# Tick offsets of the differential-attention output tail (sum-of-squares scaling, split and store of each query tile)

A Trainium2 kernel in Tile, reviewed for correctness before it was run.

## The reference

~~~python
import math
import jax, jax.numpy as jnp
from jax import lax
import numpy as np
D_MODEL = 1024
BATCH = 1
SEQ = 2048
DEPTH = 1
HEAD_DIM = 64
SB_HEADS = (D_MODEL // 2) // HEAD_DIM
DIFF_HEADS = (D_MODEL // 2) // (2 * HEAD_DIM)
SB_WIDTH = SB_HEADS * HEAD_DIM
DIFF_WIDTH = DIFF_HEADS * 2 * HEAD_DIM
MIX_WIDTH = SB_WIDTH + DIFF_WIDTH
IN_WIDTH = 3 * MIX_WIDTH
D_FF = -(-8 * D_MODEL // (3 * 256)) * 256
Q_BLOCK = 128
ROPE_THETA = 10000.0
NORM_EPS = 1e-6
SUBLN_EPS = 1e-5
kernel_name = "hybrid_stickbreak_diffattn_swiglu"
def rmsnorm(x, g, eps=NORM_EPS):
    xf = x.astype(jnp.float32)
    y = xf * lax.rsqrt(jnp.mean(xf * xf, axis=-1, keepdims=True) + eps) * g.astype(jnp.float32)
    return y.astype(x.dtype)
def rope(x, pos):
    half = HEAD_DIM // 2
    inv_freq = ROPE_THETA ** (-jnp.arange(half, dtype=jnp.float32) / half)
    ang = pos.astype(jnp.float32)[:, None] * inv_freq[None, :]
    cos, sin = jnp.cos(ang), jnp.sin(ang)
    xf = x.astype(jnp.float32)
    x1, x2 = xf[..., :half], xf[..., half:]
    return jnp.concatenate([x1 * cos - x2 * sin, x1 * sin + x2 * cos], axis=-1).astype(x.dtype)
def stick_breaking_attention(q, k, v):
    S = q.shape[2]
    scale = HEAD_DIM ** -0.5
    outs = []
    for start in range(0, S, Q_BLOCK):
        end = start + Q_BLOCK
        z = jnp.einsum('bhqd,bhkd->bhqk', q[:, :, start:end], k[:, :, :end]).astype(jnp.float32) * scale
        past = jnp.arange(end)[None, :] < jnp.arange(start, end)[:, None]
        log_beta = jax.nn.log_sigmoid(z)
        log_1m = jnp.where(past, jax.nn.log_sigmoid(-z), 0.0)
        acc = lax.cumsum(log_1m, axis=3, reverse=True) - log_1m
        w = jnp.where(past, jnp.exp(log_beta + acc), 0.0)
        outs.append(jnp.einsum('bhqk,bhkd->bhqd', w.astype(v.dtype), v[:, :, :end]))
    return jnp.concatenate(outs, axis=2)
def differential_attention(q, k, v, lam):
    S = q.shape[3]
    scale = HEAD_DIM ** -0.5
    outs = []
    for start in range(0, S, Q_BLOCK):
        end = start + Q_BLOCK
        s = jnp.einsum('bhcqd,bhckd->bhcqk', q[:, :, :, start:end], k[:, :, :, :end]).astype(jnp.float32) * scale
        causal = jnp.arange(end)[None, :] <= jnp.arange(start, end)[:, None]
        p = jax.nn.softmax(jnp.where(causal, s, -jnp.inf), axis=-1)
        a = p[:, :, 0] - lam * p[:, :, 1]
        outs.append(jnp.einsum('bhqk,bhkd->bhqd', a.astype(v.dtype), v[:, :, :end]))
    return jnp.concatenate(outs, axis=2)
def setup_inputs(seed: int = 0) -> dict:
    key = jax.random.key(seed)
    ks = jax.random.split(key, 16)
    f32 = jnp.float32
    nrm = lambda k, shape, s: jax.random.normal(k, shape, f32) * s
    return {
        "x": nrm(ks[0], (BATCH, SEQ, D_MODEL), 1.0),
        "attn_norm_g": 1.0 + nrm(ks[1], (DEPTH, D_MODEL), 0.02),
        "w_in": nrm(ks[2], (DEPTH, D_MODEL, IN_WIDTH), D_MODEL ** -0.5),
        "diff_q_norm_g": 1.0 + nrm(ks[3], (DEPTH, HEAD_DIM), 0.02),
        "diff_k_norm_g": 1.0 + nrm(ks[4], (DEPTH, HEAD_DIM), 0.02),
        "lambda_q1": nrm(ks[5], (DEPTH, HEAD_DIM), 0.1),
        "lambda_k1": nrm(ks[6], (DEPTH, HEAD_DIM), 0.1),
        "lambda_q2": nrm(ks[7], (DEPTH, HEAD_DIM), 0.1),
        "lambda_k2": nrm(ks[8], (DEPTH, HEAD_DIM), 0.1),
        "diff_subln_g": 1.0 + nrm(ks[9], (DEPTH, 2 * HEAD_DIM), 0.02),
        "w_o": nrm(ks[10], (DEPTH, MIX_WIDTH, D_MODEL), MIX_WIDTH ** -0.5),
        "ffn_norm_g": 1.0 + nrm(ks[11], (DEPTH, D_MODEL), 0.02),
        "w_gate": nrm(ks[12], (DEPTH, D_MODEL, D_FF), D_MODEL ** -0.5),
        "w_up": nrm(ks[13], (DEPTH, D_MODEL, D_FF), D_MODEL ** -0.5),
        "w_down": nrm(ks[14], (DEPTH, D_FF, D_MODEL), D_FF ** -0.5),
    }
def reference(x, attn_norm_g, w_in, diff_q_norm_g, diff_k_norm_g, lambda_q1, lambda_k1,
              lambda_q2, lambda_k2, diff_subln_g, w_o, ffn_norm_g, w_gate, w_up, w_down):
    B, S, _ = x.shape
    pos = jnp.arange(S, dtype=jnp.int32)
    for layer in range(DEPTH):
        lambda_init = 0.8 - 0.6 * math.exp(-0.3 * layer)
        h = rmsnorm(x, attn_norm_g[layer])
        proj = h @ w_in[layer]
        sb_q, sb_k, sb_v, d_q, d_k, d_v = jnp.split(
            proj, [SB_WIDTH, 2 * SB_WIDTH, 3 * SB_WIDTH,
                   3 * SB_WIDTH + DIFF_WIDTH, 3 * SB_WIDTH + 2 * DIFF_WIDTH], axis=-1)
        to_heads = lambda t: t.reshape(B, S, SB_HEADS, HEAD_DIM).transpose(0, 2, 1, 3)
        sb_out = stick_breaking_attention(to_heads(sb_q), to_heads(sb_k), to_heads(sb_v))
        sb_out = sb_out.transpose(0, 2, 1, 3).reshape(B, S, SB_WIDTH)
        to_pair = lambda t: t.reshape(B, S, DIFF_HEADS, 2, HEAD_DIM).transpose(0, 2, 3, 1, 4)
        dq = rope(rmsnorm(to_pair(d_q), diff_q_norm_g[layer]), pos)
        dk = rope(rmsnorm(to_pair(d_k), diff_k_norm_g[layer]), pos)
        dv = d_v.reshape(B, S, DIFF_HEADS, 2 * HEAD_DIM).transpose(0, 2, 1, 3)
        lam = (jnp.exp(jnp.sum(lambda_q1[layer].astype(jnp.float32) * lambda_k1[layer].astype(jnp.float32)))
               - jnp.exp(jnp.sum(lambda_q2[layer].astype(jnp.float32) * lambda_k2[layer].astype(jnp.float32)))
               + lambda_init)
        d_out = differential_attention(dq, dk, dv, lam)
        d_out = rmsnorm(d_out, diff_subln_g[layer], SUBLN_EPS) * (1.0 - lambda_init)
        d_out = d_out.transpose(0, 2, 1, 3).reshape(B, S, DIFF_WIDTH)
        mix = jnp.concatenate([sb_out, d_out.astype(sb_out.dtype)], axis=-1)
        x = x + mix @ w_o[layer]
        h2 = rmsnorm(x, ffn_norm_g[layer])
        x = x + (jax.nn.silu(h2 @ w_gate[layer]) * (h2 @ w_up[layer])) @ w_down[layer]
    return x
_drawn_inputs = setup_inputs
def setup_inputs(seed=0):
    import zlib
    import numpy as np
    out = dict(_drawn_inputs(seed))
    spreads = {}
    factors = {'diff_q_norm_g': 4.333,
     'diff_k_norm_g': 5.493,
     'lambda_q1': 8.0,
     'lambda_k2': 2.981,
     'diff_subln_g': 5.082,
     'ffn_norm_g': 4.516}
    for name, (base, spread) in spreads.items():
        noise = np.random.default_rng([zlib.crc32(name.encode()), seed]).standard_normal(out[name].shape)
        drawn = base * np.exp(spread * noise) if base else spread * noise
        out[name] = __import__('jax').numpy.asarray(drawn.astype(out[name].dtype))
    for name, factor in factors.items():
        out[name] = (out[name] * factor).astype(out[name].dtype)
    return out
~~~

## The kernel before

This version passed the check below.

Parts that the change does not touch are left out, as marked.

~~~python
from contextlib import ExitStack
import concourse.bass as bass
import concourse.tile as tile
from concourse import mybir
from concourse._compat import with_exitstack
F32 = mybir.dt.float32
F16 = mybir.dt.float16
BF16 = mybir.dt.bfloat16
I32 = mybir.dt.int32
AF = mybir.ActivationFunctionType
ALU = mybir.AluOpType
AX = mybir.AxisListType
PSUM = bass.MemoryType.PSUM
S = 2048
D = 1024
KB = D // 128
NT = S // 128
HT = NT // 2
NC = S // 512
DFF = 2816
FB = DFF // 128
SBP = 4
NG = 8
OUT_SC = 2.0 ** -16
LAMBDA_INIT = 0.2
NORM_EPS = 1e-6
SUBLN_EPS = 1e-5
# ... lines 28 to 55 left out
):
# ... lines 57 to 68 left out
    const = ctx.enter_context(tc.tile_pool(name="const", bufs=1))
    sm = ctx.enter_context(tc.tile_pool(name="sm", bufs=1))
    clock = Ticks()
    def small(name, n=1, bufs=4, dt=F32):
        return sm.tile([128, n], dt, tag=name, name=name, bufs=bufs)
# ... lines 74 to 94 left out
    class Split:
        def __init__(self, raw, hi, lo, isw):
            self.a = raw, hi, lo, isw
        def peak(self):
            self.mx = small("wmx", dt=BF16, bufs=3)
# ... lines 100 to 117 left out
        def high(self):
            raw, hi, _, _ = self.a
            nc.scalar.activation(hi, raw, AF.Copy, scale=self.sw)
        def low(self):
            raw, hi, lo, _ = self.a
            nc.vector.scalar_tensor_tensor(lo, raw, self.sw, hi, ALU.mult, ALU.subtract)
    pe = [0]
    def mm(ps, lhsT, rhs, start, stop):
# ... lines 126 to 146 left out
    def transpose_split(hn, hi, lo, i, ps_pool, tag, ident):
        t = (ps_pool(tag, KB * 128).rearrange("p (k n) -> p k n", k=KB) if callable(ps_pool)
             else ps_pool.tile([128, KB, 128], F32, tag=tag, name="tT"))
        for k in range(KB):
            nc.tensor.transpose(t[:, k, :], hn[:, k * 128:(k + 1) * 128], ident)
        ts = slice(i * 128, (i + 1) * 128)
        nc.scalar.copy(hi[:, :, ts], t)
        big(nc.vector.tensor_sub, lo[:, :, ts], t, hi[:, :, ts])
    ones_b = const.tile([128, 128], BF16, name="ones_b")
    mhalf = const.tile([128, 16], F32, name="mhalf")
    rrow = const.tile([128, NG], F32, name="rrow")
# ... lines 158 to 160 left out
    hT_p = hT_x.enter_context(tc.tile_pool(name="hT", bufs=1, side="right"))
    kctx = ExitStack()
    wsp = ctx.enter_context(tc.tile_pool(name="wsp", bufs=6))
    wrp = ctx.enter_context(tc.tile_pool(name="wrp", bufs=1))
    qp = kctx.enter_context(tc.tile_pool(name="qp", bufs=4))
    iso = const.tile([128, 1], F32, name="iso")
    res, wos = {}, []
    def raw_tile():
        return wrp.tile([128, D], F32, tag="raw", name="raw")
    with ExitStack() as actx:
        ac = actx.enter_context(tc.tile_pool(name="ac", bufs=1))
        OWN = (3,)
        kp = actx.enter_context(tc.tile_pool(name="kp", bufs=8 - len(OWN)))
        vp = actx.enter_context(tc.tile_pool(name="vp", bufs=8 - len(OWN)))
        onp = actx.enter_context(tc.tile_pool(name="onp", bufs=2))
        mxp = actx.enter_context(tc.tile_pool(name="mxp", bufs=2))
        rgp = actx.enter_context(tc.tile_pool(name="rgp", bufs=1))
        psp = actx.enter_context(tc.tile_pool(name="psp", bufs=1, space=PSUM))
        psum = psp.tile([128, 8 * 512], F32, name="psum")
# ... lines 180 to 194 left out
        ident = onp.tile([128, 128], F32, tag="on", name="ident")
        nc.sync.dma_start(out=ident, in_=ident_in)
        h_hi = hT_p.tile([128, KB, S], F16, name="h_hi")
        h_lo = hT_p.tile([128, KB, S], F16, name="h_lo")
        sh = ac.tile([128, 1], F32, name="sh")
        ish = ac.tile([128, 1], F32, name="ish")
        ident_b = ac.tile([128, 128], BF16, name="ident_b")
        mask_b = ac.tile([128, 128], BF16, name="mask_b")
        mask_p = ac.tile([128, 2, 64], BF16, name="mask_p")
        nlam = ac.tile([128, 1], F32, name="nlam")
        lnk = ac.tile([128, 1], F32, name="lnk")
        qkg = ac.tile([128, 2, 64], F32, name="qkg")
        ds_sc = ac.tile([128, 1], F32, name="ds_sc")
        nds_sc = ac.tile([128, 1], F32, name="nds_sc")
        gsc = ac.tile([128, NG, 6], F32, name="gsc")
        class Ring:
            def __init__(self, name, n, shape, dt, pool=rgp):
                self.all = [pool.tile(shape, dt, tag=f"{name}{i}", name=name) for i in range(n)]
# ... lines 213 to 223 left out
        mop = more_x.enter_context(tc.tile_pool(name="mop", bufs=1))
# ... lines 225 to 229 left out
        def settle():
            if not pools:
# ... lines 232 to 236 left out
                for name, bufs in (("csp", 1), ("stp", 2), ("rtp", 1)):
                    pools[name] = actx.enter_context(tc.tile_pool(name=name, bufs=bufs))
# ... lines 239 to 263 left out
        def constants():
# ... lines 265 to 267 left out
            for i in range(2):
                nc.vector.tensor_mul(lam_t[:, 2 * i, :], lam_t[:, 2 * i, :],
                                     lam_t[:, 2 * i + 1, :])
                nc.vector.reduce_sum(lam_s[:, i:i + 1], lam_t[:, 2 * i, :], axis=AX.X)
            clock.at(1, lambda: nc.scalar.activation(lam_s, lam_s, AF.Exp), "hi")
            clock.at(2, lambda: lambdas(lam_s))
            for h in range(4):
                nc.vector.tensor_scalar(rrow[:, SBP + h:SBP + h + 1], subg,
                                        (1.0 - LAMBDA_INIT) * 2.0 ** -11, None, ALU.mult)
        def lambdas(lam_s):
            kap = small("kap", bufs=1)
            vt = nc.vector.tensor_scalar
            chain.extend([
# ... lines 281 to 287 left out
                lambda: nc.vector.reciprocal(kap, kap),
                lambda: clock.at(1, lambda: nc.scalar.activation(lnk, kap, AF.Ln), "hi")])
            qk_sc = small("qk_sc", 6, bufs=1)
            steps = [norm_scale(qkg[:, j, :], qk_sc[:, j:j + 1], qk_sc[:, 2 + j:3 + j], 10,
# ... lines 292 to 301 left out
        END, DONE = "end", "done"
        def prep(g, t, raw=None):
# ... lines 304 to 313 left out
            w2 = wsp.tile([128, 2, KB, 128], F16, tag="ws", name="ws")
            sp = Split(raw, flat(w2[:, 0]), flat(w2[:, 1]), cs_t[g][:, t:t + 1])
            def finish():
                flush()
                clock.at(0, sp.high, "hi")
                clock.at(1, low)
            def low():
# ... lines 321 to 393 left out
        def wo_split(kk):
            raw = wo_load(kk)
            if kk < 6:
                w = wsp.tile([128, 2, KB, 128], F16, tag="ws", name="ws")
                w = w.rearrange("p u k c -> p u (k c)")
            else:
                w = qp.tile([128, 2, 2, 512], F16, tag="q", name="q")
# ... lines 401 to 404 left out
            def low():
                nc.vector.scalar_tensor_tensor(w[:, 1], raw, sc, w[:, 0], ALU.mult, ALU.subtract)
                wos.append(w)
                prepared()
            clock.at(2, high, "hi")
            clock.at(3, low)
        def weights(g):
            while len(wsl.get(g, ())) < 3:
                if totals:
                    yield from bank_totals()
                else:
                    yield END
        def halved(ps, hi, lo):
            nc.scalar.activation(hi, ps, AF.Copy, scale=OUT_SC)
            nc.vector.scalar_tensor_tensor(lo, ps, OUT_SC, hi, ALU.mult, ALU.subtract)
        def by_parity(k):
            return k.rearrange("p (r n) -> p r n", r=2)
        def project_sb(c, g):
            cs = slice(c * 512, (c + 1) * 512)
            q = qp.tile([128, 2, 2, 512], F16, tag="q", name="q")[:, 0]
            k = kp.tile([128, 2, 512], F16, tag="k", name="k")
            v = vp.tile([128, 4, 2, 128], F16, tag="v", name="v")
# ... lines 427 to 460 left out
        def project_diff(c, g):
            q = qp.tile([128, 2, 2, 512], F16, tag="q", name="q")
            k = kp.tile([128, 2, 512], F16, tag="k", name="k")
            v = vp.tile([128, 4, 2, 128], F16, tag="v", name="v")
# ... lines 465 to 473 left out
            st = pools["stp"].tile([128, 2, 4, 2, 64], F32, tag="st", name="st")
# ... lines 475 to 507 left out
            def squares():
                r["cs"] = pools["csp"].tile([128, 2, 4, 32], F32, tag="cs", name="cs")
# ... lines 510 to 512 left out
                r["rt"] = pools["rtp"].tile([128, 1024], F32, tag="rt", name="rt")
# ... lines 514 to 566 left out
                    clock.at(1, begin)
                    return
                roping[0] = True
                squares()
                clock.at(1, rstd)
                clock.at(3, lambda: normalise(0))
                clock.at(3, lambda: normalise(1))
                clock.at(4, lambda: rotate(0))
                clock.at(5, lambda: rotate(1))
                clock.at(7, high)
                clock.at(8, low)
                clock.at(8, finish)
            clock.at(2, begin)
        def project(c, g):
            return (project_sb if g < SBP else project_diff)(c, g)
        def store_mix(g, t0, n, st):
            nc.sync.dma_start(out=mix_d[g, :, :, t0:t0 + n], in_=st[:, :, 0:n])
        gps = []
        def units_sb(g):
            for s in range(NT // 2):
                ctx_s = {}
                for c in range(s // 2, -1, -1):
                    step = {}
                    for a in range(2):
                        yield unit_sb(g, s, c, a, ctx_s, step)
        def unit_sb(g, s, c, a, cx, step):
            cd, o = s // 2, (s % 2) * 256
            diag = c == cd
            KW = (o + 256 if diag else 512) // 128
            PA = 64 * KW
            P = PA - 64 if diag and a == 0 else PA
            W = 2 * P
            u = {}
            def scores():
                need(g, cd)
                q, k = qkv[g][cd][0], qkv[g][c][1]
                z = u["z"] = place("z", 1024).rearrange("p (h n) -> p h n", h=2)
                qs = slice(o + a * 128, o + a * 128 + 128)
                zs = [z[:, h, 0:W].rearrange("p (r n) -> p r n", r=2) for h in range(2)]
                for j, (x, y) in enumerate(((0, 0), (0, 1), (1, 0))):
                    pe[0] -= W
                    for h in range(2):
                        hs = slice(h * 64, h * 64 + 64)
                        mm(zs[h], q[hs, x, qs], by_parity(k[hs, y])[:, :, 0:P], j == 0,
                           j == 2 and not diag)
                if diag:
                    for h in range(2):
                        mm(zs[h][:, :, P - 64:P], ident_b, mask_p, False, True)
            def main():
                z, sc = u["z"], scl[g]
                if not gps:
                    gps.extend((pps.take(), pps.take()))
                if a == 0:
                    gps.reverse()
                if g == SBP - 1 and s == 0:
                    retire()
                gp = gps[0].rearrange("p (a h n) -> p a h n", a=2, h=2)[:, a]
                bt = pps.take()
                be = bt[:, 0:2 * W].rearrange("p (h n) -> p h n", h=2)
                nc.scalar.activation(be, z[:, :, 0:W], AF.Sigmoid, scale=sc[:, 0:1])
                nc.scalar.activation(gp[:, :, 0:P], z[:, :, 0:P], AF.Sigmoid, scale=sc[:, 1:2])
                nc.scalar.activation(z[:, :, P:W], z[:, :, P:W], AF.Sigmoid, scale=sc[:, 1:2])
                for h in range(2):
                    ga = gp[:, h, 0:P][:, ::-1]
                    nc.vector.tensor_tensor_scan(
                        ga, ga, z[:, h, P:W][:, ::-1],
                        2.0 ** 14 if diag else cx[a][:, h, 0:1], ALU.mult, ALU.mult)
                nc.vector.tensor_mul(be[:, :, 0:P], be[:, :, 0:P], z[:, :, P:W])
                clock.run("low")
                if diag:
                    nc.vector.memset(gp[:, :, P:P + 1], 2.0 ** 14)
                else:
                    nc.vector.tensor_reduce(gp[:, :, P], cx[a][:, :, 0:1], axis=AX.X, op=ALU.max)
                cx[a] = gp
                b4 = be.rearrange("p h (r n) -> p h r n", r=2)
                nc.gpsimd.tensor_mul(b4, b4, gp[:, :, 1:P + 1].rearrange(
                    "p h (r n) -> p h r n", r=1).to_broadcast([128, 2, 2, P]))
                b3 = be.rearrange("p h (r n) -> p (h r) n", r=2)
                def pairs(w):
                    return w[:, 0:256 * KW].rearrange("p (b n) -> p b n", b=4)
                def turned(w, y):
                    if a == 0:
                        step[y] = wts.take()
                    nc.sync.dma_start_transpose(out=blocks(y)[:, 0:2 * KW, a, :],
                                                in_=w[:, 0:256 * KW])
                def high():
                    wh = u["wh"] = whs.take()
                    if P < PA:
                        nc.gpsimd.memset(pairs(wh)[:, :, P:PA], 0.0)
                    nc.scalar.copy(pairs(wh)[:, :, 0:P], b3)
                    turned(wh, 0)
                def low():
                    wl = whs.take()
                    if P < PA:
                        nc.vector.memset(pairs(wl)[:, :, P:PA], 0.0)
                    nc.vector.tensor_sub(pairs(wl)[:, :, 0:P], b3, pairs(u["wh"])[:, :, 0:P])
                    turned(wl, 1)
                    whs.give(u["wh"])
                    whs.give(wl)
                    pps.give(bt)
                clock.at(2, high, "hi")
                clock.at(3, low, "low")
                if a == 1:
                    clock.at(6 if g < SBP - 1 else 5, values, "")
            def blocks(y):
                return flat(step[y]).rearrange("p (b a q) -> p b a q", a=2, q=128)
            def values():
                if diag:
                    cx["acc"] = place("av", 256)
                acc, v = cx["acc"], qkv[g][c][2]
                for kb in range(KW):
                    vb = kb % (PA // 128) * 2 + kb // (PA // 128)
                    for j, (x, y) in enumerate(((0, 0), (0, 1), (1, 0))):
                        pe[0] -= 256
                        for h in range(2):
                            hs = slice(h * 64, h * 64 + 64)
                            mm(acc[hs, :], v[:, vb, x, hs],
                               blocks(y)[:, h * KW + kb].rearrange("p a q -> p (a q)"),
                               diag and kb == 0 and j == 0, c == 0 and kb == KW - 1 and j == 2)
                for y in range(2):
                    wts.give(step[y])
                if c == 0:
                    clock.at(2, store, "")
            def store():
                st = mxp.tile([128, 2, 256], F16, tag="mx", name="mxs")
                nc.scalar.activation(st[:, 0, :], cx["acc"], AF.Copy, scale=2.0 ** -14)
                nc.vector.scalar_tensor_tensor(st[:, 1, :], cx["acc"], 2.0 ** -14, st[:, 0, :],
                                               ALU.mult, ALU.subtract)
                clock.at(1, lambda: store_mix(g, s * 256, 256, st))
            return scores, None, main, W, 3 * W + 384 * KW + (256 if diag else 0)
        def units_diff(g):
            for i in range(NT):
                L = (i + 1) * 128
                cx = {"p": {}, "chunks": [(b, min(L, b + 1024)) for b in range(0, L, 1024)]}
                for m in (1, 0):
                    for j in range(len(cx["chunks"])):
                        yield unit_diff(g, i, m, j, cx)
        def unit_diff(g, i, m, j, cx):
            L = (i + 1) * 128
            chunks = cx["chunks"]
            b, e = chunks[j]
            n = len(chunks)
            u = {}
            def scores():
                need(g, i // 4)
                q = qkv[g][i // 4][0]
                iq = slice((i % 4) * 128, (i % 4 + 1) * 128)
                z = u["z"] = place("z", 1024)
                for o in range(b, e, 512):
                    W = min(512, e - o)
                    k = qkv[g][o // 512][1]
                    last = o + W == L
                    zz = z[:, o - b:o - b + W]
                    for y in range(2):
                        mm(zz, q[:, y, m, iq], k[:, m, 0:W], y == 0, y == 1 and not last)
                    if last:
                        mm(z[:, L - 128 - b:L - b], ident_b, mask_b, False, True)
            def front():
                if m == 1 and j == 0:
                    cx["mx"] = small("mx", 6, bufs=3)
                    cx["nb"] = small("nb", 2, bufs=3)
                    cx["su"] = small("su", 6, bufs=3)
                    cx["cf"] = small("cf", 4, bufs=8)
                mx = cx["mx"]
                jj = 2 * j + m
                big(nc.vector.reduce_max, mx[:, jj:jj + 1], u["z"][:, 0:e - b], axis=AX.X)
                if j > 0:
                    nc.vector.tensor_reduce(mx[:, 4 + m:5 + m], mx[:, m:4:2], axis=AX.X,
                                            op=ALU.max)
            def main():
                mx, nb, su = cx["mx"], cx["nb"], cx["su"]
                jj = 2 * j + m
                if j == 0:
                    top = mx[:, m:m + 1] if n == 1 else mx[:, 4 + m:5 + m]
                    nc.scalar.activation(nb[:, m:m + 1], top, AF.Identity, scale=nds_sc, bias=lnk)
                while gps:
                    pps.give(gps.pop())
                cx["t", m, j] = pps.take()
                pt = cx["t", m, j][:, 0:e - b]
                nc.scalar.activation(pt, u["z"][:, 0:e - b], AF.Exp, scale=ds_sc,
                                     bias=nb[:, m:m + 1], accum_out=su[:, jj:jj + 1])
                cx["p"][m, j] = pt
                if m == 0 and j == n - 1:
                    clock.at(1, coefs, "ev")
                    for jc in range(n - 1, -1, -1):
                        clock.at(2 + n - jc, lambda jc=jc: mix(jc))
                        clock.at(3 + n - jc, lambda jc=jc: high(jc), "hi")
                        clock.at(4 + n - jc, lambda jc=jc: low(jc))
                    clock.at(7 + n, values, "mid")
                    clock.at(8 + n, copy, "")
                    clock.at(9 + n, power)
                    clock.at(10 + n, store_high, "hi")
                    clock.at(11 + n, store, "")
            def coefs():
                su, cf = cx["su"], cx["cf"]
                steps = []
                su0, su1 = su[:, 0:1], su[:, 1:2]
                if n == 2:
                    steps.append(lambda: nc.vector.tensor_reduce(
                        su[:, 4:6], su[:, 0:4].rearrange("p (j m) -> p m j", m=2), axis=AX.X,
                        op=ALU.add))
                    su0, su1 = su[:, 4:5], su[:, 5:6]
                steps += [lambda: nc.vector.reciprocal(cf[:, 0:1], su1),
                          lambda: nc.vector.tensor_scalar(cf[:, 1:2], cf[:, 0:1], su0, nlam,
                                                          ALU.mult, ALU.mult)]
                def eps():
                    nc.gpsimd.tensor_scalar(cf[:, 2:3], su0, su0, scl[g][:, 2:3],
                                            ALU.mult, ALU.mult)
                clock.at(1, eps, "hi")
                chain.extend(steps)
            def mix(jc):
                flush()
                p0, p1 = cx["p"][0, jc], cx["p"][1, jc]
                big(nc.vector.scalar_tensor_tensor, p0, p1, cx["cf"][:, 1:2], p0, ALU.mult, ALU.add)
                pps.give(cx["t", 1, jc])
            def high(jc):
                p0 = cx["p"][0, jc]
                w = p0.shape[-1]
                cx["th", jc] = whs.take()
                wh = cx["wh", jc] = cx["th", jc][:, 0:w]
                nc.scalar.copy(wh, p0)
                cx["wt", jc] = [transposed(wh, w)]
            def low(jc):
                p0, wh = cx["p"][0, jc], cx["wh", jc]
                w = p0.shape[-1]
                tl = whs.take()
                wl = tl[:, 0:w]
                big(nc.vector.tensor_sub, wl, p0, wh)
                cx["wt", jc].append(transposed(wl, w))
                for ring, t in ((whs, cx["th", jc]), (whs, tl), (pps, cx["t", 0, jc])):
                    ring.give(t)
            def values():
                acc = cx["acc"] = place("av1", 128)
                for jc in range(n - 1, -1, -1):
                    b0, e0 = chunks[jc]
                    w, wt = e0 - b0, cx["wt", jc]
                    for r in range(0, w, 128):
                        kg = (b0 + r) // 128
                        v = qkv[g][kg // 4][2]
                        vh, vl = v[:, kg % 4, 0, :], v[:, kg % 4, 1, :]
                        ah, al = (t[:, r:r + 128] for t in wt)
                        mm(acc, ah, vh, jc == n - 1 and r == 0, False)
                        mm(acc, ah, vl, False, False)
                        mm(acc, al, vh, False, jc == 0 and r + 128 == w)
                    halves_free.extend(wt)
            def copy():
                on = cx["on"] = onp.tile([128, 128], F32, tag="on", name="on")
                nc.scalar.copy(on, cx["acc"])
                ss = cx["ss"] = small("oss", bufs=4)
                nc.scalar.activation(cx["acc"], cx["acc"], AF.Square, accum_out=ss)
            def power():
                ss = cx["ss"]
                nc.gpsimd.tensor_scalar(ss, ss, 2.0 ** -22 / 128, cx["cf"][:, 2:3], ALU.mult,
                                        ALU.add)
                rsqrt(ss, ss)
            def store_high():
                on, ss = cx["on"], cx["ss"]
                st = mxp.tile([128, 2, 256], F16, tag="mx", name="mxs")
                cx["oh"] = st.rearrange("p a (u d) -> p a u d", u=2)
                nc.scalar.activation(cx["oh"][:, 0, 0, :], on, AF.Copy, scale=ss)
            def store():
                on, ss = cx["on"], cx["ss"]
                oh, st = cx["oh"][:, 0], cx["oh"][:, 1]
                nc.vector.scalar_tensor_tensor(oh[:, 1, :], on, ss, oh[:, 0, :], ALU.mult,
                                               ALU.subtract)
                nc.sync.dma_start_transpose(out=st, in_=oh.rearrange("p u d -> p (u d)"))
                clock.at(1, lambda: store_mix(g, i * 128, 128, st))
            return scores, front, main, (e - b) + (0.35 * L if m == 0 and j == n - 1 else 0), (
                2 * (e - b) + (3 * L if m == 0 and j == n - 1 else 0))
        def own(g):
            return (2, 3) if g < SBP else OWN
        def other(g):
            return () if g + 1 == NG else tuple(range(4 - len(own(g + 1))))
        def filler(g):
            if g == 0:
                prepare(1)
            for c in own(g):
                yield from project(c, g)
            if g + 2 < NG:
                prepare(g + 2)
            if g == NG - 2:
                enqueue(*[lambda kk=kk: wo_peak(kk) for kk in range(NG)], wo_total,
                        *[lambda kk=kk: wo_split(kk) for kk in range(3)])
            for c in other(g):
                yield from project(c, g + 1)
            if g == NG - 1:
                hT_x.close()
                yield from output_sb()
        late = [False]
        def output_sb():
            rp = res["x"] = ExitStack()
            acc_p = rp.enter_context(tc.tile_pool(name="acc", bufs=1, side="right"))
            accs = res["acc"] = [acc_p.tile([128, HT, D], F32, tag=n, name=n)
                                 for n in ("acc_a", "acc_b")]
            enqueue(*[lambda kk=kk: wo_split(kk) for kk in range(3, 6)])
            mts = {}
            def load(i):
                if i % 2 == 0:
                    mt = mts[i // 2] = pools["stp"].tile([128, SBP, 2, 256], F16, tag="st", name="mt")
                    for u in range(2):
                        nc.sync.dma_start(
                            out=mt[:, :, u, :],
                            in_=mix_d[0:SBP, :, u, i * 128:i * 128 + 256].rearrange(
                                "g p t -> p g t"))
                nc.sync.dma_start(out=accs[i // HT][:, i % HT, :], in_=xr[i])
            load(0)
            load(1)
            for i in range(NT):
                while staged[0] and i + 2 < NT:
                    yield END
                if i + 2 < NT:
                    load(i + 2)
                while len(wos) < SBP:
                    yield from bank_totals()
                    yield END
                ms = slice((i % 2) * 128, (i % 2 + 1) * 128)
                mt = mts[i // 2]
                for n in range(4):
                    ns = slice(n * 256, (n + 1) * 256)
                    ps = pj_tile("po")
                    for kk in range(SBP):
                        mm3(ps, mt[:, kk, 0, ms], mt[:, kk, 1, ms], wos[kk][:, 0, ns],
                            wos[kk][:, 1, ns], kk == 0, kk == SBP - 1)
                    row = accs[i // HT][:, i % HT, ns]
                    add = (row, ps, iso, row, ALU.mult, ALU.add)
                    clock.at(1, lambda add=add: nc.vector.scalar_tensor_tensor(*add), "mid")
                    yield END
                if late[0] or i == NT - 1:
                    if late[0] is not None:
                        enqueue(*[lambda kk=kk: wo_split(kk) for kk in range(6, NG)])
                    late[0] = None
        fills = {}
        def need(g, c):
            while c not in qkv[g]:
                next(fills[g], None)
                tick()
        def tick():
            clock.run("ev")
            clock.run("")
            clock.run("mid")
            clock.run(None)
            clock.step()
        g1 = flat(wts.free[-1]).bitcast(F32)
        xts = {}
        def load_x(i):
            xts[i] = pps.take()
            nc.sync.dma_start(out=xts[i][:, 0:D], in_=xr[i])
        nc.sync.dma_start(out=g1, in_=attn_norm_g.to_broadcast([128, D]))
        load_x(0)
        first = []
        for t in range(3):
            load_x(t + 1)
            q = qp.tile([128, 2, 2, 512], F16, tag="q", name="raw0")
            first.append(prep(0, t, q.rearrange("p u m n -> p (u m n)").bitcast(F32)))
        run_steps(norm_scale(g1, ish, sh, 9))
        def both():
            yield from project(0, 0)
            yield from project(1, 0)
        early, more = both(), None
        hns = {}
        def norm_in(i):
            pt, rs = hns.pop(i)
            xt, hn = xts.pop(i), pt[:, 0:D]
            big(nc.vector.scalar_tensor_tensor, hn, xt[:, 0:D], rs, g1, ALU.mult, ALU.mult)
            pps.give(xt)
            def turn_in():
                transpose_split(hn, h_hi, h_lo, i, place, "z", ident)
                pps.give(pt)
            clock.at(1, turn_in)
        for i in range(NT + 2):
            if i < NT:
                clock.at(1, lambda i=i: norm_in(i))
                if 0 <= i < 0 + 3:
                    sp, finish = first[i - 0]
                    clock.at(1, sp.peak)
                    clock.at(2, lambda sp=sp, finish=finish: total(sp, finish))
            clock.run("ev")
            for kind in ("mid", ""):
                clock.run(kind)
            if i < NT:
                hn = pps.take()
                hns[i] = hn, norm_rstd(xts[i][:, 0:D], hn[:, 0:D])
                if 3 < i + 3 < NT:
# ... lines 950 to 968 left out
        PROJ = 3 * KB * 512 * 3
# ... lines 970 to 1035 left out
    HC = D // 2
    ORDER = (1, 2, 6, 5, 7, 4, 3)
    t_p = ctx.enter_context(tc.tile_pool(name="tp", bufs=1, side="right"))
    tq = {k: t_p.tile([128, 2, KB // 2, HC], F16, tag=f"t{k}", name=f"t{k}") for k in ORDER}
    fst = t_p.tile([128, FB // 2, 8], F32, tag="fst", name="fst")
    sh2 = t_p.tile([128, 1], F32, tag="sh2", name="sh2")
    ish2 = t_p.tile([128, 1], F32, tag="ish2", name="ish2")
    spare = accs[1].rearrange("p i d -> p (i d)")
    raws = [spare[:, c:c + 2 * D].rearrange("p (k c) -> p k c", k=KB) for c in (0, 4 * D)]
    J = FB // 2
    def tiny(name, n=1, bufs=1, dt=F32):
        return t_p.tile([128, n], dt, tag=name, name=name, bufs=bufs)
    class Pair:
# ... lines 1049 to 1054 left out
        def tile(self, n):
            self.w[n] = wsp.tile([128, 2, KB, 128], F16, tag="ws", name="fs")
            return self.w[n]
        def peak(self, m):
# ... lines 1059 to 1061 left out
            sq = self.tile(m).rearrange("p m k c -> p (m k c)").bitcast(BF16)
# ... lines 1063 to 1106 left out
        def split(self, n):
            k = ORDER[n]
            w = self.w[n] if n in self.w else self.tile(n)
# ... lines 1110 to 1131 left out
    pw_p = ctx.enter_context(tc.tile_pool(name="pw", bufs=7, space=PSUM))
    pm_p = ctx.enter_context(tc.tile_pool(name="pm", bufs=1, space=PSUM))
    def work():
        return pw_p.tile([128, 512], F32, tag="pw", name="pw")
    def pm():
        return pm_p.tile([128, 512], F32, tag="pm", name="pm")
    res["s1"] = t_p.tile([128, 2, KB // 2, 128], F32, tag="s1", name="s1")
# ... lines 1139 to 1157 left out
    def run_all():
        for kind in ("hi", "acc", "lo", "", None):
            clock.run(kind)
    with ExitStack() as octx:
        mt_p = octx.enter_context(tc.tile_pool(name="mt", bufs=4))
        ot_p = octx.enter_context(tc.tile_pool(name="ot", bufs=4))
        tt_p = octx.enter_context(tc.tile_pool(name="tt", bufs=2))
        hhs = [qp.tile([128, 2, 2, 512], F16, tag="q", name="hh") for _ in range(2)]
# ... lines 1166 to 1169 left out
        def load_o(i):
            mt = mts[i // 2] = mt_p.tile([128, NG - SBP, 2, 256], F16, tag="mt", name="mt")
# ... lines 1172 to 1181 left out
        def after(i, pss):
# ... lines 1183 to 1190 left out
            hn = hns[i] = ot_p.tile([128, D], F32, tag="ot", name="hn2")
            rs = norm_rstd(row, hn)
            clock.at(1, lambda: normalised(i, row, hn, rs))
            if i >= HT // 2:
                clock.at(2, lambda: combine(i - HT // 2, i), "hi")
        def combine(a, b):
            b11, b21 = hns[a][:, 0:HC], hns[a][:, HC:D]
            b12, b22 = hns[b][:, 0:HC], hns[b][:, HC:D]
            t1 = tt_p.tile([128, HC], F32, tag="tt", name="t1")
            t2 = tt_p.tile([128, HC], F32, tag="tt", name="t2")
# ... lines 1201 to 1210 left out
            for k, src in ((1, b11), (2, b21), (3, b22)):
                split(k, src)
            clock.at(1, rest, "hi")
        for t, i in enumerate(tokens):
            mt = mts[i // 2]
# ... lines 1216 to 1231 left out
            if 4 <= r < 13:
                clock.at(0, lambda r=r: first.prepare(r), "hi" if r > 7 else "lo")
            if r == 8:
                clock.at(0, lambda: first.total(pm()), "hi")
            if r == 10:
                clock.at(0, first.bound, "hi")
                clock.at(1, first.factors, "lo")
            clock.step()
# ... lines 1240 to 1243 left out
    with ExitStack() as fctx:
        at_p = fctx.enter_context(tc.tile_pool(name="at", bufs=2))
        bg_p = fctx.enter_context(tc.tile_pool(name="bg", bufs=2))
        sc_p = fctx.enter_context(tc.tile_pool(name="sc", bufs=6))
        cc_p = fctx.enter_context(tc.tile_pool(name="cc", bufs=6))
# ... lines 1249 to 1254 left out
        def copies(y):
            s = [sc_p.tile([128, HC], F32, tag="sc", name="sc") for _ in range(2)]
# ... lines 1257 to 1262 left out
        def cell(pr, f, h, s, y):
            cs = slice(h * HC, (h + 1) * HC)
            at = pr.at
            g = cc_p.tile([128, HC], F32, tag="cc", name="cg")
            u = cc_p.tile([128, HC], F32, tag="cc", name="cu")
# ... lines 1268 to 1277 left out
        def product(pr, n):
            k = ORDER[n]
            w, t = pr.w.pop(n), tq[k]
            if k == 1:
                pr.at = at_p.tile([128, 2, 2, 2 * HC], F16, tag="at", name="at")
# ... lines 1283 to 1325 left out
        def down(pr, q):
            for i in (2 * q, 2 * q + 1):
# ... lines 1328 to 1338 left out
                if pr.j == J - 1:
                    def store(i=i):
                        nc.sync.dma_start(out=outr[pr.p * HT + i], in_=acc[:, i, :])
                        if pr.p == 0:
                            nc.sync.dma_start(out=acc[:, i, :], in_=x_d[i])
                    clock.at(0, store)
        def second_half(q):
            a, b = HT + q, HT + HT // 2 + q
            x, rs = {}, {}
            def load():
                for i in (a, b):
                    x[i] = bg_p.tile([128, D], F32, tag="hn", name="hn2")
                    nc.sync.dma_start(out=x[i], in_=x_d[i - HT])
            def hh():
                return bg_p.tile([128, 2, HC], F16, tag="hh", name="hh")
# ... lines 1354 to 1415 left out
_INS = ['x', 'attn_norm_g', 'w_in', 'diff_q_norm_g', 'diff_k_norm_g', 'lambda_q1', 'lambda_k1',
        'lambda_q2', 'lambda_k2', 'diff_subln_g', 'w_o', 'ffn_norm_g', 'w_gate', 'w_up', 'w_down']
_OUTS = [((1, 2048, 1024), 'float32')]
# ... lines 1419 to 1428 left out
def kernel(**inputs):
# ... lines 1430 to 1438 left out
    for name, a in data.items():
        a = _np.ascontiguousarray(a)
        arrays[f"in_{name}_dram"] = a
        args.append(nc.dram_tensor(f"in_{name}_dram", a.shape, _mybir.dt.from_np(a.dtype), kind="ExternalInput").ap())
    for i, (shape, dtype) in enumerate(_OUTS):
        dt = _mybir.dt.from_np(_np.dtype(dtype))
        args.append(nc.dram_tensor(f"out_{i}_dram", shape, dt, kind="ExternalOutput").ap())
# ... lines 1446 to 1450 left out
~~~

## The change

After the value matmuls of a differential-attention query tile, the kernel copies the accumulator out of PSUM, sums its squares, turns the sum into a reciprocal norm, and stores the scaled rows as two fp16 halves. The change moves the last three stages (`power`, `store_high`, `store`) one clock tick later and leaves `copy` where it was. The GpSimd power step then gets a full tick of distance from the ScalarE square that feeds it, so the in-order queues should stall less. The arithmetic and the buffers stay the same.

~~~diff
--- before.py
+++ after.py
@@ -753,11 +753,11 @@
                         clock.at(3 + n - jc, lambda jc=jc: high(jc), "hi")
                         clock.at(4 + n - jc, lambda jc=jc: low(jc))
                     clock.at(7 + n, values, "mid")
                     clock.at(8 + n, copy, "")
-                    clock.at(9 + n, power)
-                    clock.at(10 + n, store_high, "hi")
-                    clock.at(11 + n, store, "")
+                    clock.at(10 + n, power)
+                    clock.at(11 + n, store_high, "hi")
+                    clock.at(12 + n, store, "")
             def coefs():
                 su, cf = cx["su"], cx["cf"]
                 steps = []
                 su0, su1 = su[:, 0:1], su[:, 1:2]
~~~

## The check

The check is the build for the chip, then a run in the instruction-level simulator with its race detector on. The run must end, and the outputs must be finite and agree with the reference within bounds. The ways it can end:

A. it passes
B. a data race: two accesses to the same memory (SBUF, PSUM or DRAM) that nothing orders, a PSUM bank conflict among them
C. a semaphore race: a wait that different increments can meet, or an increment or clear that is not ordered with a wait and can change what the wait sees
D. deadlock or hang: instructions wait on each other for ever, whether the build finds the cycle, the simulator stops, or the run times out
E. NaN or inf turns up in an output or on the way
F. wrong values: finite, but they differ from the reference by more than the check allows
G. a read of memory that was never written or still holds another tile's data, or an access out of bounds
H. the build refuses the kernel: no space, an operand or instruction that the hardware rules do not allow, or a check of the builder such as low-precision accumulation
I. the chip stops the program with an error

## The review, before the run

The edit changes only when instructions are issued in code. `values` stays at 7+n and `copy` at 8+n. `power`, `store_high` and `store` move to 10+n, 11+n and 12+n, and `store_mix` still follows `store` by one tick. What can break is buffer lifetime, the order between stages, or the final drain.

**Data order in one tile.** `copy` writes `on` and `ss`. `power` updates `ss` on GpSimd, `store_high` reads `on` and `ss` on ScalarE, and `store` reads `on`, `ss` and `oh`. The code order among these four is unchanged. Tile derives the semaphores from access history, so neither a race nor an early read follows.

**PSUM.** `cx["acc"]` is last touched by the Square in `copy`, which did not move. `power` and later stages use SBUF only. Bank reuse through `place("av1", 128)` is as before.

**`onp`, tag `on`, bufs=2.** This is the tight buffer. Its life runs from `copy` to `store`, formerly 3 ticks and now 4. Assume one tick per unit.
- n=1 gives two units per tile. `copy(i)` is at M+9 and `store(i)` at M+13, while `copy(i+2)` is also at M+13. Both have kind "". `store(i)` was registered four ticks earlier, so a list kept in insertion order runs it first and two slots suffice.
- n=2 gives four units per tile. `copy` is at M+10, `store` at M+14, and the next `copy` at M+14. At most two tiles are live.
- From i=7 to i=8, `store(7)` comes before `copy(8)`, which is safe.
- At a group boundary, take M=47 for i=15, then 49 and 51 for the next group's tiles 0 and 1. `copy(15)` is at 57, `copy(0)` at 58 and `copy(1)` at 60. `store(15)` is now at 61 instead of 60, so code order briefly wants three `on` tiles.

Does that third tile deadlock? `copy(1)` must wait for the release of `on(15)`, which needs `store_high(15)` and `store(15)`. These depend on `on(15)`, `ss(15)`, `cf(15)` and an `mx` slot released by tile 13's earlier `store_mix`. None depends on `copy(1)` or on anything behind it. Tile allocates at first write and may schedule other ready work first, so the two stores go ahead of the blocked copy. There is no cycle, only a possible short stall.

**`oss`, bufs=4.** First written in `copy`, last read in `store`. At most three are live, including at the boundary.

**`cf`, bufs=8.** First written in the `coefs` steps, from M+1 on, and last read in `power` at M+10+n. With a new tile every two ticks, about five are live.

**`mxp`, bufs=2.** `store_high`, `store` and `store_mix` keep their relative spacing, so demand is the same, shifted by one tick. At the change from stick-breaking to differential units the later start only widens the gap.

**Manual rings `pps`, `whs`, `wts` and `halves_free`.** Every take and give sits in a stage that did not move.

**DRAM `mix_d`.** The differential rows are stored one tick later. `output_sb` reads only groups 0 to SBP-1, so it is unaffected. The later `load_o` reads the differential groups and needs the last `store_mix` traced first.

**Least trusted place.** The drain after the last unit is in the omitted lines. The last `store_mix` now lands at M+15 instead of M+14. A drain that runs until the clock is empty absorbs this. A hard-coded tick count could drop the final tile's store or run it after its pool closes. Nothing shown suggests a fixed count, and the other stages already mix several offsets.

**Numerics, layouts, space.** Operands, dtypes, scales and tile shapes are identical, and no new allocation appears.

Chances: A 0.85, B 0.01, C 0.01, D 0.06, E 0.01, F 0.02, G 0.02, H 0.02, I 0.00.

Forecast: A

## The result

The version deadlocked.

~~~text
DeadlockException: Deadlock detected!
Tile on_12060 (needed by I-12061, InstTensorCopy from kernel.py::814) is waiting for a slot of tag 'on' (without tag= or offset=, a tile's tag is its name) of pool 'onp' (bufs=2); all of that tag's slots are held by on_11949, on_11992.
If the tiles on a line above must be live at the same time, raise bufs= for their tag or give some of them another tag.
  line 1446, in kernel: with _tile.TileContext(nc) as tc:
~~~

## The repair

A later version passed the same check. Against the failing version:

~~~diff
--- before.py
+++ after.py
@@ -749,20 +749,20 @@
                 if m == 0 and j == n - 1:
                     clock.at(1, coefs, "ev")
                     for jc in range(n - 1, -1, -1):
                         clock.at(2 + n - jc, lambda jc=jc: mix(jc))
                         clock.at(3 + n - jc, lambda jc=jc: high(jc), "hi")
                         clock.at(4 + n - jc, lambda jc=jc: low(jc))
                     clock.at(7 + n, values, "mid")
                     clock.at(8 + n, copy, "")
                     clock.at(10 + n, power)
-                    clock.at(11 + n, store_high, "hi")
-                    clock.at(12 + n, store, "")
+                    clock.at(10 + n, store_high, "hi")
+                    clock.at(11 + n, store, "")
             def coefs():
                 su, cf = cx["su"], cx["cf"]
                 steps = []
                 su0, su1 = su[:, 0:1], su[:, 1:2]
                 if n == 2:
                     steps.append(lambda: nc.vector.tensor_reduce(
                         su[:, 4:6], su[:, 0:4].rearrange("p (j m) -> p m j", m=2), axis=AX.X,
                         op=ALU.add))
                     su0, su1 = su[:, 4:5], su[:, 5:6]
~~~

## Why

The message names the buffer. Counting down from the diff's line numbers, line 814 is `nc.scalar.copy(on, cx["acc"])`, the first write of an `on` tile in `copy`. Its pool is `onp = actx.enter_context(tc.tile_pool(name="onp", bufs=2))`. A third `on` tile was wanted while two were held.

An `on` tile lives from `copy` to its last reader, the `scalar_tensor_tensor` in `store`. The change leaves `clock.at(8 + n, copy, "")` alone and moves `store` from 11+n to 12+n. The life grows from three ticks to four.

The count below assumes one tick per unit and consecutive groups; the driving loop is omitted. M is the tick of a tile's last `main`. A tile with n=2 has four units and a tile with n=1 has two.

- Within the n=1 range, `store(i)` is now in the same tick and kind as `copy(i+2)`.
- Within the n=2 range, at most two tiles are live.
- At a group boundary, let i=15 have M=47. The next group's tiles 0 and 1 then have M=49 and 51. Their copies come at 57, 58 and 60.
- `store(15)` came at 60 before the change and comes at 61 after it.

The old version already had `store(15)` and `copy(1)` in the same tick and kind, and it passed. Either the tie goes to the earlier-registered store, or the tie did no harm because `store_high(15)`, at 59, was already ahead of `copy(1)`. The n=1 tie has the same form, with `store_high(i)` one tick earlier, so on this count it is harmless, and the boundary is where three tiles overlap.

Code order there is `copy(15)`, `copy(0)`, `copy(1)`, then `store(15)`. `copy(1)` waits for a slot held by the tiles of 15 and 0. The older one is released only after `store(15)`, which is written later and needs `store_high(15)`.

`store_high(15)` is due at tick 60, kind "hi". The repaired version puts `power` (no kind) and `store_high` ("hi") in one tick and passes. So "hi" most likely runs after the kindless work, or the scale would be read before `power` finishes it. In `tick()` the "" work precedes `clock.run(None)`, where "hi" work falls. On that reading `store_high(15)` follows `copy(1)`, and both are ScalarE instructions.

If the build keeps ScalarE in that order, the cycle closes: the copy waits for a release that needs an instruction queued behind it. That the build did not move `store_high(15)` ahead is inferred from the message. The exact scheduler rule is not shown.

The repair sets `store_high` to 10+n and `store` to 11+n. The life is three ticks again. As in the first version, `store(15)` at 60 shares its tick with `copy(1)`, and `store_high(15)` at 59 is ahead of both. If the tie goes to the store, two slots suffice in code order.

By the reading of "hi" above, `store` cannot move alone. With `store` alone at 11+n and `store_high` at 11+n "hi", `store` would by the same reading run before the high half exists (not run). `clock.at(10 + n, power)` is unchanged in the passing version, so the later `power` was not the fault.

Raising `bufs` of `onp` to 3 would also remove the shortage, if SBUF has room (not run). The evidence does not settle which trip the tile numbers in the message belong to.

## On a chip

The build refuses the kernel, so no program reaches a chip. Had the instructions been emitted in this order with a wait on the slot, the chip would hang as well: the Trainium skill's page "PSUM — Partial Sum Buffer" says the ScalarE queue is strict FIFO, so a copy waiting on work that needs a ScalarE instruction behind it never starts. That rests on the inferred order of `copy` and `store_high`.

## The review in hindsight

The review found the right buffer and, on the count above, the right place. It counted that "code order briefly wants three `on` tiles" at the group boundary, then dismissed it.

The step that went wrong is "None depends on `copy(1)` or on anything behind it. Tile allocates at first write and may schedule other ready work first, so the two stores go ahead of the blocked copy." It checked data and slot dependences only. It took the freedom to reorder as a guarantee that the later instructions would pass the blocked one.

Two lines should have stopped it. `nc.scalar.copy(on, cx["acc"])` and `nc.scalar.activation(cx["oh"][:, 0, 0, :], on, AF.Copy, scale=ss)` run on the same engine, and the release of the old tile needs the second. The review never placed `store_high(15)` against `copy(1)`; both fall at tick 60.

Its own numbers also showed that the old version had no spare tick, since `store(15)` at 60 met `copy(1)` at 60. On those numbers a one-tick longer life had to exceed `bufs=2` in code order. With that written down, 0.06 for D was far too low.

## What to carry to other kernels

When a stage of a software pipeline is moved later, recompute the life of every tile from first write to last reader, and compare the peak with `bufs` at changes of rhythm such as group boundaries as well as in steady state. If code order wants one tile more than the slots, expect a deadlock where the build keeps the engine in that order and the release needs an instruction queued behind the blocked first write. Check in particular whether the holder's remaining readers sit on the waiter's engine, and do not count on the scheduler to move them forward.
